# Two-layer trunk with sparse attention, a delta-rule layer and squared-ReLU MLPs

A Trainium2 kernel in Tile, and a series of changes to it. Each change is traced through the code, then its result is given.

The kernel runs a sparse-attention layer and a delta-rule layer, each followed by a squared-ReLU MLP, over two halves of 512 tokens. Weight chunks go from DRAM into `raw`, are split into a high and a low F32R tile in the rings `W`, `WM` and a few temporary ones, and `mm3` multiplies them on TensorE in three matmuls per step. Each MLP half is a generator, `mlp_half`, which yields after every projection and every accumulated output tile, so that other code can interleave with it. PSUM is split into eight banks under the tags of `BANKS`, first for the even layer and then, in a new pool, for the odd one. Tile places the semaphores and slots; a tile waits until earlier tiles in its slot are released, and tiles of one tag are first written in code order.

## The inputs

The reference program's inputs, by name, type and shape:

~~~text
x: float32 [1, 1024, 1024]
mix_norm: float32 [2, 1024]
mlp_norm: float32 [2, 1024]
w_ff1: float32 [2, 1024, 4096]
w_ff2: float32 [2, 4096, 1024]
ev_w_in: float32 [1, 1024, 1736]
ev_kv_norm: float32 [1, 128]
ev_w_uk: float32 [1, 128, 64]
ev_w_uv: float32 [1, 128, 64]
ev_pool_w: float32 [1, 4, 128, 128]
ev_pool_scale: float32 [1, 512]
ev_w_out: float32 [1, 1024, 1024]
od_w_in: float32 [1, 1024, 4112]
od_conv_w: float32 [1, 4, 3072]
od_a_log: float32 [1, 8]
od_dt_bias: float32 [1, 8]
od_o_norm: float32 [1, 128]
od_w_out: float32 [1, 1024, 1024]
final_norm: float32 [1024]
~~~

## The kernel

This version passes the check below. Parts that the changes do not touch are left out, as marked.

~~~python
from collections import deque
from contextlib import ExitStack
from itertools import chain
import numpy as np
import concourse.bass as bass
import concourse.tile as tile
from concourse import mybir
from concourse._compat import with_exitstack
F32 = mybir.dt.float32
F32R = mybir.dt.float32r
BF16 = mybir.dt.bfloat16
I32 = mybir.dt.int32
U32 = mybir.dt.uint32
U16 = mybir.dt.uint16
AF = mybir.ActivationFunctionType
OP = mybir.AluOpType
P = 128
D = 1024
L = 1024
HL = 512
KT = D // P
NH = 8
EPS = 1e-6
NEG = -1e30
FF = 4096
T_COLS, T_ROWS = 5.6, 1.4
TOPK = 256
LEVELS = (2, 4, 8, 16, 32, 64)
STAGGER = 8
EARLY = 60
FILL = (6.6, 4.8)
BANKS = {"even": {"g": 2, "o": 1, "t": 5}, "odd": {"g": 2, "o": 1, "d": 2, "t": 3}}
C_ID, C_ONE = 0, P
C_ALL = P + 2
C_SWAP, C_CAUS = 0, P
C_WSEL = 3 * P
C_CNT = C_WSEL + 8
C_EVEN = C_CNT + 64
C_TRI, C_DM, C_LM, C_M1, C_I32, C_LV = 0, P, 2 * P, 3 * P, 3 * P + 32, 3 * P + 64
C_ODD = C_LV + 16 * 4
R_MIX = 0
R_MLP = 16
R_FIN = 32
R_PSC = 40
R_KVN = 44
R_ON = 45
R_CONV = 46
R_ALOG = R_CONV + 96
R_DT = R_ALOG + 8
R_N = R_DT + 8
def const_tables():
# ... lines 52 to 74 left out
    sel = (r % 32 == np.arange(8)[None, :]).astype(np.float32)
    return {"ca": c, "ce": e, "co": o, "cs": sel}
def rope_table():
    inv = np.float32(10000.0) ** (-np.arange(0, 64, 2, dtype=np.float32) / np.float32(64))
    ang = np.arange(L, dtype=np.float32)[:, None] * inv[None, :].astype(np.float32)
    p = np.arange(P)
    cos = np.cos(ang).T[p % 32]
    sin = np.sin(ang).T[p % 32] * np.where((p % 64) < 32, -1.0, 1.0).astype(np.float32)[:, None]
    t = np.stack([cos, sin], axis=1).astype(np.float32)
    return np.ascontiguousarray(t.reshape(P, 2, 2, HL).transpose(2, 0, 1, 3).reshape(2, P, 2 * HL))
KEYS = ["ckv", "kiwi"] + [("qi", p) for p in range(4)]
EVEN_A = KEYS + [("u", 0), ("u", 1), ("u", 2), ("q", 0), ("u", 3), ("q", 1), ("q", 2), ("q", 3)]
EVEN_B = KEYS[:2] + list(chain(*((("u", p), ("qi", p)) for p in range(4))))
def urgent(n):
    def wrap(f):
        def inner(self, *args, **kw):
            with self.tc.high_priority(offset=n):
                return f(self, *args, **kw)
        return inner
    return wrap
class Ring:
    def __init__(self, pool, name, n, cols, usual=None):
        self.pool, self.name, self.n, self.cols, self.usual = pool, name, n, cols, usual or cols
        self.count = 0
    def get(self, dtype=F32, cols=None):
        c = cols or self.usual
        self.count += 1
        assert c * mybir.dt.size(dtype) <= 4 * self.cols
        return self.pool.tile([P, c], dtype, name=self.name, tag=self.name, bufs=self.n)
    def parts(self):
        return self.get(F32R)
class Trunk:
    def __init__(self, ctx, tc, I, out):
        self.tc, self.nc, self.I, self.out = tc, tc.nc, I, out
        nc = self.nc
        self.stack = ctx
        cp = self.pool("consts")
        self.sm = self.pool("small", 2)
        nc.scalar.preload_act_table_set("exp_and_others")
        self.ca = cp.tile([P, C_ALL], F32, name="ca")
        self.prm = cp.tile([P, R_N], F32, name="prm")
        self.ident, self.ones = self.ca[:, C_ID:C_ID + P], self.ca[:, C_ONE:C_ONE + 2]
        wp = self.pool("weights")
        self.W, self.WM, self.raw = Ring(wp, "w", 6, 512), Ring(wp, "wm", 4, 512), Ring(wp, "raw", 2, 512)
        mp = self.pool("common")
        self.X, self.Y, self.T = Ring(mp, "x", 8, 1024), Ring(mp, "y", 4, 1024), Ring(mp, "temps", 5, 528, 512)
        self.H = [Ring(mp, f"h{n}", 8, 512) for n in range(2)]
        self.background, self.masked, self.pace = [], {0, 1}, 3
    def pool(self, name, bufs=1, stack=None, side=None):
        return (stack or self.stack).enter_context(
            self.tc.tile_pool(name=name, bufs=bufs, side=side, reuse_waits="tile"))
    def c(self, at, n=P):
        return self.cx[:, at:at + n]
    def banks(self, name, stack):
        self.n_banks = BANKS[name]
        self.ps = stack.enter_context(self.tc.tile_pool(name=f"psum {name}", bufs=1, space=bass.MemoryType.PSUM,
                                                        reuse_waits="tile"))
    def bank(self, tag="t"):
        tag = tag if tag in self.n_banks else "t"
        return self.ps.tile([P, 512], F32, name=f"ps_{tag}", tag=tag, bufs=self.n_banks[tag])
    def small(self, n, name, bufs=2):
        return self.sm.tile([P, n], F32, name=name, tag=name, bufs=bufs)
    def copy(self, out, in_):
        self.nc.scalar.activation(out, in_, AF.Copy)
    def rest(self, lo, full, hi, pool=True):
        eng = self.nc.gpsimd if pool else self.nc.vector
        eng.tensor_tensor(lo, full, hi.bitcast(F32), op=OP.subtract)
    def split(self, out, full, pool=True):
        self.copy(out[:, 0:512], full)
        self.rest(out[:, 512:1024], full, out[:, 0:512], pool)
    def plan(self, **streams):
        self.queue = {n: deque(t) for n, t in streams.items()}
        self.ready = {n: deque() for n in streams}
        self.rings, self.ahead, self.loaded = {}, {}, dict.fromkeys(streams, 0)
        for n in streams:
            self.room(n, self.WM if n == "m" else self.W)
    def room(self, st, *rings, ahead=None):
        self.rings[st] = rings
        self.ahead[st] = sum(r.n // 2 for r in set(rings)) - 1 if ahead is None else ahead
    def prefetch(self, st, n):
        nc = self.nc
        while self.queue[st] and len(self.ready[st]) < n:
            key, src, cols = self.queue[st].popleft()
            rings = self.rings[st]
            ring = rings[self.loaded[st] % len(rings)]
            self.loaded[st] += 1
            hi, lo = ring.get(F32R)[:, :cols], ring.get(F32R)[:, :cols]
            full = self.raw.get()[:, :cols]
            nc.sync.dma_start(full, src)
            self.copy(hi, full)
            self.rest(lo, full, hi)
            self.ready[st].append((key, hi, lo, ring))
    def chunk(self, key, st="a"):
        self.prefetch(st, 1)
        k, hi, lo, _ = self.ready[st].popleft()
        assert k == key, (k, key)
        self.prefetch(st, self.ahead[st])
        return hi, lo
    def columns(self, key, st="a", cols=P):
        for n in range(2):
            yield [t.rearrange("p (k c) -> p k c", k=KT // 2) for t in self.chunk((key, n), st)]
    def tick(self, n=1):
        for _ in range(n):
            for g in list(self.background):
                if self.step_background(g) is self:
                    self.background.remove(g)
    @urgent(50)
    def step_background(self, g):
        return next(g, self)
    def drain(self):
        while self.background:
            self.tick()
    def mm3(self, ps, wh, wl, xh, xl, start, stop):
        mm = self.nc.tensor.matmul
        mm(ps, wh, xh, start=start, stop=False)
        mm(ps, wh, xl, start=False, stop=False)
        mm(ps, wl, xh, start=False, stop=stop)
    def project(self, key, x, cols=P, tag="g", st="a"):
        ps = self.bank(tag)
        for n, w in enumerate(self.columns(key, st, cols)):
            for j in range(KT // 2):
                k = n * KT // 2 + j
                self.mm3(ps[:cols], w[0][:, j], w[1][:, j], x[k][:, 0:512], x[k][:, 512:1024], k == 0, k == KT - 1)
        self.tick(self.pace)
        return ps
    def rsqrt(self, m, n, out=None):
        v = self.nc.vector
        y = self.small(n, "rs_y") if out is None else out
        t = self.small(n, "rs_t")
        v.tensor_scalar(t.bitcast(I32), m.bitcast(I32), 1, None, op0=OP.logical_shift_right)
        v.tensor_scalar(y.bitcast(I32), t.bitcast(I32), -1, 0x5F3759DF, op0=OP.mult, op1=OP.add)
        for _ in range(3):
            v.scalar_tensor_tensor(t, y, -0.5, y, op0=OP.mult, op1=OP.mult)
            v.tensor_tensor(t, t, m, op=OP.mult)
            v.scalar_tensor_tensor(y, t, 1.5, y, op0=OP.add, op1=OP.mult)
        return y
    def over_partitions(self, cols):
        ps = self.bank()
        for c in range(4):
            self.nc.tensor.transpose(ps[:, c * P:(c + 1) * P], cols[:, c:c + 1].to_broadcast([P, P]), self.ident)
        return ps
    def rstd(self, sq, n):
        return self.over_partitions(self.rstd_cols(sq, n))
    def rstd_cols(self, sq, n, out=None):
        nc = self.nc
        ps = self.bank()
        for c in range(4):
            nc.tensor.matmul(ps[:, 2 * c:2 * c + 2], sq[:, c * P:(c + 1) * P], self.ones[:, 0:2], start=True, stop=True)
        m = self.small(4, "rs_m")
        nc.vector.tensor_scalar(m, ps[:, :8].rearrange("p (c x) -> p c x", x=2)[:, :, 0], 1.0 / n, EPS,
                                op0=OP.mult, op1=OP.add)
        return self.rsqrt(m, 4, out)
    def norm_scale(self, h):
        return self.rstd(self.squares(h), D)
    def squares(self, h):
        acc = None
        for t in h:
            acc = self.add_square(acc, t)
        return acc
    def add_square(self, acc, t):
        sq = self.T.get()
        self.nc.scalar.activation(sq, t, AF.Square)
        if acc is None:
            return sq
        self.nc.vector.tensor_tensor(acc, acc, sq, op=OP.add)
        return acc
    def norm(self, h, gain, ring=None):
        return self.normed(h, gain, self.norm_scale(h), ring)
    def normed(self, h, gain, r, ring=None):
        x = []
        for k in range(KT):
            f = self.T.get()
            self.nc.vector.scalar_tensor_tensor(f, h[k], self.prm[:, gain + k:gain + k + 1], r, op0=OP.mult, op1=OP.mult)
            s = (ring or self.X).parts()
            self.split(s, f, k % 2 == 0)
            x.append(s)
        return x
    def rotate(self, p, ps2, s, p_in_psum=False):
        nc = self.nc
        cos, sin = self.ropes[s][:, 0:512], self.ropes[s][:, 512:1024]
        t1, r = self.T.get(), self.T.get()
        (nc.vector if p_in_psum else nc.gpsimd).tensor_tensor(t1, p, cos, op=OP.mult)
        nc.vector.tensor_tensor(r, ps2, sin, op=OP.mult)
        nc.vector.tensor_tensor(r, r, t1, op=OP.add)
        return r
    def key_stacks(self, r, ring):
        s = ring.parts()
        self.split(s, r, False)
        return s
# ... lines 264 to 274 left out
    def scores(self, q, j, keys, n, i):
        out = []
        for c in range(i // 4 + 1):
            w = min(512, (i + 1) * P - c * 512)
            ps = self.bank()
            lhs = q[:, n * 512 + j * P:n * 512 + (j + 1) * P]
            for v in range(2):
                self.nc.tensor.matmul(ps[:, :w], lhs, keys[c][:, v * 512:v * 512 + w], start=v == 0, stop=v == 1)
            out.append((c * 512, w, ps))
        return out
    def gained(self, h, k, x):
        nc = self.nc
        f, gain = self.T.get(), self.prm[:, R_MIX + k:R_MIX + k + 1]
        nc.vector.tensor_scalar(f, h[k], gain, None, op0=OP.mult)
        t = self.X.parts()
        nc.scalar.activation(t[:, 0:512], h[k], AF.Copy, scale=gain)
        self.rest(t[:, 512:1024], f, t[:, 0:512], k % 2 == 0)
        x.append(t)
    def even_scales(self, acc):
        r = self.rstd_cols(acc, D, self.small(4, "even_r"))
        n8 = self.small(4, "even_n8")
        self.nc.vector.tensor_scalar(n8, r, -0.125, None, op0=OP.mult)
        r8 = self.small(4, "even_r8")
        self.nc.vector.tensor_scalar(r8, r, 0.125, None, op0=OP.mult)
        self.scales.append((r, n8, r8))
# ... lines 300 to 336 left out
    def even_second(self):
        nc = self.nc
        hs = []
        for k in range(0, KT, 2):
            t = self.PB.get().rearrange("p (k t) -> p k t", k=2)
            nc.sync.dma_start(t, self.I["xt"][k * P:(k + 2) * P, HL:L].rearrange("(k p) t -> p k t", k=2))
            hs += [t[:, 0], t[:, 1]]
        self.even_scales(self.squares(hs))
        return hs
# ... lines 346 to 389 left out
    def swapped(self, ps):
        pc = self.A.get()
        self.copy(pc, ps)
        ps2 = self.A.get()
        for at in range(0, P, 32):
            self.nc.sync.dma_start(ps2[at:at + 32], pc[at ^ 32:(at ^ 32) + 32])
        return pc, ps2
    def even_index(self, s, p, ps):
        pc = self.swapped(ps)
        yield
        self.qis.append(self.query_stacks(pc, s, self.Y))
        if s == 0:
            yield
            for _ in self.index_scores(s, p):
                pass
# ... lines 405 to 435 left out
    def even_query(self, s, p, ps):
        pc = self.swapped(ps)
        yield
        self.qs[s].append(self.query_stacks(pc, s, self.Q))
# ... lines 440 to 475 left out
    def even_steps(self, s, x, keys, first=()):
        first = deque(first)
        late = {"ckv": self.even_latent, "kiwi": self.even_index_keys, "qi": self.even_index, "u": self.even_pool,
                "q": self.even_query}
        for key in keys:
            name, *n = [key] if isinstance(key, str) else key
            ps = first.popleft() if first else self.project(key, x, 72 if name == "kiwi" else P)
            g = late[name](s, *n, ps)
            next(g)
            self.step_late()
            self.late.append(g)
            yield
    def step_late(self):
        for g in list(self.late):
            if next(g, self) is self:
                self.late.remove(g)
    def topk(self, blocks, nv):
        nc = self.nc
        v = nc.vector
        G = len(blocks)
# ... lines 496 to 503 left out
        def count(g, th, op, of=None):
            v.tensor_scalar(junk[:, :size[g]], sc[g] if of is None else of, th, 0.0, op0=op, op1=OP.add,
                            accum_out=col(cnt, g))
        def halves(g):
            return sc[g].bitcast(U16).rearrange("p (n two) -> p n two", two=2)
        def turn(g):
            v.tensor_scalar(sc[g], sc[g], col(sg, g), None, op0=OP.mult)
# ... lines 511 to 569 left out
    def probs(self, i, par, q, ring, total):
# ... lines 571 to 575 left out
        for n, (at, wd, pb) in enumerate(banks):
            bias = self.c(C_CAUS + (1 - i) * P, nk * P) if i < 2 else self.mask[i][:, at:at + wd]
            nc.vector.tensor_tensor_reduce(pr[:, at:at + wd], pb[:, :wd], bias, 1.0, NEG,
                                           op0=OP.add, op1=OP.max, accum_out=mx[:, n:n + 1])
        nm = mx[:, 2:3]
        n8, r8 = (t[:, i % 4:i % 4 + 1] for t in self.scales[i // 4][1:])
        if len(banks) == 2:
            nc.vector.scalar_tensor_tensor(nm, mx[:, 0:1], mx[:, 1:2], n8, op0=OP.max, op1=OP.mult)
        else:
            nc.vector.tensor_scalar(nm, mx[:, 0:1], n8, None, op0=OP.mult)
        nc.scalar.activation(pr[:, :nk * P], pr[:, :nk * P], AF.Exp, bias=nm, scale=r8, accum_out=total)
        return pr
    def values(self, i, prs, out):
        nc = self.nc
        nk = i + 1
        for at in range(0, nk, 4):
            n = min(4, nk - at)
            pts = []
            for pr in prs:
                pt, t = self.bank(), self.A.get()
                for kb in range(n):
                    nc.tensor.transpose(pt[:, kb * P:(kb + 1) * P], pr[:, (at + kb) * P:(at + kb + 1) * P], self.ident)
                if pts:
                    nc.vector.tensor_copy(t[:, :n * P], pt[:, :n * P])
                else:
                    self.copy(t[:, :n * P], pt[:, :n * P])
                pts.append(t)
# ... lines 603 to 607 left out
    def attend(self, blocks, qs, ring, ya):
        nc = self.nc
        units = [(p, i) for p in range(4) for i in blocks]
        ready, at = deque(), {}
        for unit in units + [None]:
            if unit:
                p, i = unit
                while i not in self.masked or len(qs) <= p:
                    yield
                if p not in at:
                    at[p] = self.bank("o"), self.small(8, "sums", bufs=3), None
                n, prs = i % 4, []
                for par in range(2):
                    prs.append(self.probs(i, par, qs[p], ring, at[p][1][:, 2 * n + par:2 * n + par + 1]))
                    yield
                ready.append((*unit, n, prs))
                if n == 3:
                    at[p] = *at[p][:2], self.T.get()
                    nc.vector.reciprocal(at[p][1], at[p][1])
                    bc = at[p][2].rearrange("p (n c) -> p n c", n=8), at[p][1][:, :, None].to_broadcast([P, 8, 64])
                    self.copy(*bc)
            if unit is None or len(ready) > 1:
                p, i, n, prs = ready.popleft()
                po, _, f = at[p]
                self.values(i, prs, po[:, n * P:(n + 1) * P])
                if n == 3:
                    rc = self.bank()
                    for c in range(4):
                        nc.tensor.transpose(rc[:, c * P:(c + 1) * P], f[:, c * P:(c + 1) * P], self.ident)
                    self.copy(f, rc)
                    nc.vector.tensor_tensor(f, po, f, op=OP.mult)
                    y = self.Q.parts()
                    self.split(y, f)
                    ya.append(y)
    def even_out(self, s, ya, yb, ring):
        nc = self.nc
        y = []
        for b in yb:
            t = ring.parts()
            self.split(t, b)
            y.append(t)
        yield
        y = ya + y
        for m in range(KT):
            if s == 0:
                h = self.h[0][m]
            else:
                h = self.h[1][m] = self.H[1].get()
                nc.sync.dma_start(h, self.I["xt"][m * P:(m + 1) * P, HL:L])
            ps = self.bank("g")
            for n, w in enumerate(self.columns(("eo", m))):
                for j in range(KT // 2):
                    k = (KT // 2 * n + j + KT // 2) % KT
                    self.mm3(ps, w[0][:, j], w[1][:, j], y[k][:, 0:512], y[k][:, 512:1024], n + j == 0,
                             n == 1 and j == KT // 2 - 1)
            nc.vector.tensor_tensor(h, ps, h, op=OP.add)
            yield
    @urgent(100)
    def squared(self, ps, ring):
        nc = self.nc
        r, y = self.T.get(), ring.parts()
        nc.scalar.activation(r, ps, AF.Relu)
        nc.scalar.activation(y[:, 0:512], r, AF.Square)
        nc.vector.tensor_tensor(r, r, r, op=OP.mult)
        self.rest(y[:, 512:1024], r, y[:, 0:512], False)
        return y
    def accumulate(self, key, st, a, s, chunks=range(4)):
        nc = self.nc
        for c in chunks:
            w = [t.rearrange("p (n c) -> p n c", n=2) for t in self.chunk((key, c), st)]
            for m in (2 * c, 2 * c + 1):
                ps, cs = self.bank("d"), slice(m % 2 * P, (m % 2 + 1) * P)
                for n in range(2):
                    self.mm3(ps, w[0][:, n, cs], w[1][:, n, cs], a[n][:, 0:512], a[n][:, 512:1024], n == 0, n == 1)
                h = self.h[s][m]
                nc.vector.tensor_tensor(h, ps, h, op=OP.add)
                yield T_ROWS
    def mlp_order(self):
        for g in range(FF // 256 + 1):
            for n in range(2):
                yield (g if g < FF // 256 else None), n, g - 1, (2 * n, 2 * n + 1)
    def mlp_half(self, l, s, x, ring):
        a = {}
        for g, n, before, chunks in self.mlp_order():
            if g is not None:
                ps = self.project(("f1", l, 2 * g + n), x, st="m")
                if n == 0:
                    a[g] = [self.squared(ps, ring)]
                yield T_COLS
            if before >= 0:
                yield from self.accumulate(("f2", l, before), "m", a[before], s, chunks)
            if g is not None and n == 1:
                a[g].append(self.squared(ps, ring))
    def mlp_units(self, l):
        out = []
        for g, n, before, chunks in self.mlp_order():
            if g is not None:
                out += [((("f1", l, 2 * g + n), c), self.I["w1"][l, 2 * g + n][:, c * 512:(c + 1) * 512], 512)
                        for c in range(2)]
            if before >= 0:
                out += [((("f2", l, before), c), self.I["w2"][l, before, c], 512) for c in chunks]
        return out
    def silu(self, y):
        t = self.T.get()
        self.nc.scalar.activation(t, y, AF.Tanh)
        self.nc.vector.scalar_tensor_tensor(y, t, 1.0, y, op0=OP.add, op1=OP.mult)
    def odd_gates(self, x, grow):
        nc = self.nc
        v = nc.vector
        ps = self.bank("g")
        for k in range(KT):
            wh, wl = self.wba_h[:, k * 16:(k + 1) * 16], self.wba_l[:, k * 16:(k + 1) * 16]
            self.mm3(ps[:16], wh, wl, x[k][:, 0:512], x[k][:, 512:1024], k == 0, k == KT - 1)
        rows = self.T.get()
        self.copy(rows[:16], ps[:16])
        pt = self.bank()
        for c in range(4):
            nc.tensor.transpose(pt[:, c * 16:(c + 1) * 16], rows[:16, c * P:(c + 1) * P], self.ident[:16, :16])
# ... lines 726 to 735 left out
        nc.scalar.activation(sm["u"], sm["u"], AF.Ln, bias=self.ones[:, 0:1])
        v.scalar_tensor_tensor(sm["t"], sm["t"], 0.0, sm["u"], op0=OP.max, op1=OP.add)
        v.scalar_tensor_tensor(v3["g"], v3["t"], -1.0, self.ealog[:, None, :].to_broadcast([P, 4, 8]),
                               op0=OP.mult, op1=OP.mult)
        pg = self.bank()
        nc.tensor.matmul(pg[:, 0:32], self.c(C_TRI), sm["g"], start=True, stop=True)
        nc.tensor.matmul(pg[:, 32:64], self.ones[:, 0:1].to_broadcast([P, P]), sm["g"], start=True, stop=True)
        v.tensor_copy(sm["gc"], pg[:, 0:32])
        v.tensor_copy(sm["gl"], pg[:, 32:64])
        nc.scalar.activation(sm["egl"], sm["gl"], AF.Exp)
        v.tensor_tensor(sm["kdec"], sm["gl"], sm["gc"], op=OP.subtract)
        nc.scalar.activation(sm["kdec"], sm["kdec"], AF.Exp)
        pr = self.bank()
        for c in range(4):
            nc.tensor.transpose(pr[:8, c * P:(c + 1) * P], sm["gc"][:, c * 8:(c + 1) * 8], self.ident)
# ... lines 751 to 778 left out
    def odd_head(self, s, h, q, k, v, z, G, ys):
        nc = self.nc
        ve, te, ac = nc.vector, nc.tensor, nc.scalar
        C, O = self.C, self.O
# ... lines 783 to 871 left out
        for lv in LEVELS[4:]:
            y, ys_ = self.C2.get(), range(0, P, 2 * lv)
            py, pz = self.bank(), self.bank()
            for a in ys_:
                lo, up = slice(a, a + lv), slice(a + lv, a + 2 * lv)
                at_ = lambda t, c: t[lo, c * lv:(c + 1) * lv]
                r4 = lambda ap: ap.rearrange("p (c n) -> p c n", c=4)
                for c in chunks:
                    x_ = xxc[up, c * 32:(c + 1) * 32] if lv == 32 else xx[up, c * P + a + lv:c * P + a + 2 * lv]
                    te.matmul(at_(py, c), lm[up, c * P + a:c * P + a + lv], x_, start=True, stop=True)
                self.copy(y[lo, :4 * lv], py[lo, :4 * lv])
                for c in chunks:
                    x_ = xtc[lo, c * 32:(c + 1) * 32] if lv == 32 else xt[lo, c * P + a:c * P + a + lv]
                    te.matmul(at_(pz, c), x_, at_(y, c), start=True, stop=True)
                ve.tensor_scalar(r3(xx)[lo, :, up], r4(pz[lo, :4 * lv]), -1.0, None, op0=OP.mult)
                if lv == 32 and a == 0:
                    ve.transpose(r3(xt)[up, :, lo], r3(xx)[lo, :, up])
            yield
        S = self.state[:, h * P:(h + 1) * P]
        po = self.bank("o")
        for c in chunks:
            first = s == 0 and c == 0
            r, n = vb[:, cs(c)], O["vn"].get()
            p1 = self.bank()
            if not first:
                te.matmul(p1[:, :P], k[:, cs(c)], S, start=True, stop=True)
                ve.scalar_tensor_tensor(r, p1[:, :P], ns[:, c:c + 1], r, op0=OP.mult, op1=OP.add)
            te.matmul(p1[:, P:2 * P], xx[:, cs(c)], r, start=True, stop=True)
            self.copy(n, p1[:, P:2 * P])
            if not first:
                te.matmul(po[:, cs(c)], q[:, cs(c)], S, start=True, stop=False)
            te.matmul(po[:, cs(c)], at[:, cs(c)], n, start=first, stop=True)
            if s == 0 or c < 3:
                p2 = p1[:, 2 * P:3 * P]
                te.matmul(p2, kd[:, cs(c)], n, start=True, stop=True)
                if first:
                    ve.tensor_copy(S, p2)
                else:
                    ve.scalar_tensor_tensor(S, S, G["egl"][:, c, h:h + 1], p2, op0=OP.mult, op1=OP.add)
            yield
        self.live -= 2
        on = C.get()
        for c in chunks:
            ac.activation(on[:, cs(c)], po[:, cs(c)], AF.Square, accum_out=oss[:, c:c + 1])
        ve.scalar_tensor_tensor(orr, oss, 1.0 / P, ssq, op0=OP.mult, op1=OP.add)
        orr = self.rsqrt(orr, 4)
        ve.tensor_tensor(r3(on), r3(po), bc(orr), op=OP.mult)
        yield
        pt = self.bank()
        for c in chunks:
            te.transpose(pt[:, cs(c)], on[:, cs(c)], self.ident)
        ve.scalar_tensor_tensor(on, pt, self.prm[:, R_ON:R_ON + 1], z, op0=OP.mult, op1=OP.mult)
        self.live -= 1
        y = self.YH[h % 2].parts()
        self.split(y, on, False)
        ys[s, h] = y
    def odd_heads(self, x, fills):
# ... lines 929 to 931 left out
        def project(i):
            s, h = seq[i]
            if h == 0 and s == 1:
                x[s] = self.normed(self.h[s], R_MIX + 8, self.norm_scale(self.h[s]))
                yield
            t = []
            for n in range(4):
                while self.live == self.Q.n:
                    yield
                t.append(self.odd_project(s, h, n, x[s]))
                yield
                if h == 0 and n == 1:
                    G[s] = self.odd_gates(x[s], self.grow)
                    yield
            qkvz[i] = t
        def output(s, h):
            for _ in range(5):
                yield
            a = [ys.pop((s, h - 1 + n)) for n in range(2)]
            yield from self.accumulate(("oo", s, h // 2), "o", a, s)
            written[s] += 1
        def head(i):
            s, h = seq[i]
            yield from self.odd_head(s, h, *qkvz.pop(i), G[s], ys)
            if h % 2:
                outs.append(output(s, h))
        def step(gen):
            return next(gen, self) is not self
        self.live = 0
        for _ in chain(project(0), project(1)):
            pass
        ahead, nxt, fill, due = None, 2, fills[0](), 0.0
        above = False
        active, started, done, age = [], 0, 0, 0
        while done < len(seq) or outs:
            if started in qkvz and (not active or (len(active) < 3 and age >= STAGGER)):
                active.append(head(started))
                started, age = started + 1, 0
            age += 1
            for g in list(active):
                if not step(g):
                    active.remove(g)
                    done += 1
            for _ in range(2):
                if outs and not step(outs[0]):
                    outs.popleft()
            if not above and fill is None and written[0] == NH // 2:
                fill, due, above = fills[1](), 0.0, True
            if fill:
                due += FILL[above]
                while fill and due > 0:
                    t = next(fill, None)
                    if t is None:
                        fill = None
                    else:
                        due -= t
            if ahead is None and nxt < len(seq) and nxt < done + 3:
                if seq[nxt] == (1, 0) and fill:
                    for _ in fill:
                        pass
                    fill = None
                ahead, nxt = project(nxt), nxt + 1
            if ahead and not step(ahead):
                ahead = None
        self.room("m", self.WM)
        while any(t[3] is not self.WM for t in self.ready["m"]):
            next(fill)
        return fill
    def odd_units(self):
        I = self.I
        seq = [(s, h) for s in range(2) for h in range(NH)]
        return ([((("oi", s, h, n), c), I["woi"][n * 8 + h][:, c * 512:(c + 1) * 512], 512)
                 for s, h in seq for n in range(4) for c in range(2)],
                [((("oo", s, p), c), I["woo"][p, c], 512) for s in range(2) for p in range(NH // 2) for c in range(4)])
    def even_units(self):
        I = self.I
# ... lines 1008 to 1014 left out
            out += [(t[1 - n][0][:1] + (n,), *t[1 - n][1:]) for n in range(2)]
        first = EVEN_A.copy()
        first.insert(first.index(("u", 0)) + 3, "pool")
        second = EVEN_B.copy()
        second.insert(second.index(("u", 0)) + 3, "pool")
        return list(chain(*(u[k] for k in first + second))) + out + list(chain(*(u["q", p] for p in range(4)))) + out
    def even(self):
        nc, I = self.nc, self.I
        take = lambda g, n=1: [next(g, None) for _ in range(n)]
        with ExitStack() as st:
            ep = self.pool("even", stack=st, side="left")
            self.mask = {i: ep.tile([P, (i + 1) * P], BF16, name=f"mask{i}") for i in range(2, KT)}
            self.KS, self.VA = Ring(ep, "keys", 2, 1024), Ring(ep, "values", 2, 256)
            self.Q, self.A = Ring(ep, "q", 4, 1024), Ring(ep, "at", 4, 512)
            self.PB, self.rb = Ring(ep, "probs", 4, 1024), ep.tile([P, 512], F32, name="rb")
            we = Ring(ep, "we", 4, 512)
            self.room("a", self.W, we, self.W, we, self.W)
            self.kst, self.vau, self.kis, self.ropes = [], [], [], []
            st2 = st.enter_context(ExitStack())
            tp = self.pool("topk", stack=st2, side="right")
            self.JK = Ring(tp, "junk", 2, 512)
            self.score = {i: tp.tile([P, (i + 1) * P], F32, name=f"score{i}") for i in range(4, KT)}
            ya, self.yb, self.qs, self.wis, self.late = [], [[], []], [[], []], [], []
            with ExitStack() as st3:
                pp = self.pool("even project", stack=st3, side="right")
                self.cx = pp.tile([P, C_EVEN], F32, name="ce")
                self.uhist = pp.tile([P, 64], F32, name="uhist")
                self.KI, self.RO = Ring(pp, "ki", 2, 1024), Ring(pp, "rope", 1, 1024)
                self.wkv = pp.tile([P, 320], F32, name="wkv")
                self.scales, self.qis = [], []
                x, first = self.even_first()
                nc.sync.dma_start(self.wkv, I["wkv"])
# ... lines 1047 to 1056 left out
                    take(att, 3)
                    take(scores)
                while self.late:
                    take(att, 3)
                    take(scores)
                    self.step_late()
                for _ in att:
                    take(scores)
                acc, done = None, 0
                for _ in self.even_out(0, ya, self.yb[0], self.PB):
                    if done:
                        acc = self.add_square(acc, self.h[0][done - 1])
                    done += 1
                    take(scores)
                self.x0 = self.rb
                for n, _ in enumerate(self.even_steps(1, x, [("q", p) for p in range(4)])):
                    if n == 0:
                        acc = self.rstd_cols(acc, D)
                    if n == 1:
                        self.copy(self.x0, self.over_partitions(acc))
                    if n == 3:
                        self.x0 = self.normed(self.h[0], R_MLP, self.x0)
                        break
                    take(scores, 2)
                self.step_late()
                for _ in scores:
                    pass
            wp = self.pool("early", stack=st, side="left")
            self.room("m", self.WM, Ring(wp, "wme", 4, 512))
            fill = self.mlp_half(0, 0, self.x0, self.Y)
            taken = 0
            def more(n):
                nonlocal taken
                while n and taken < EARLY:
                    next(fill)
                    n, taken = n - 1, taken + 1
                    if taken == EARLY - 8:
                        self.room("m", self.WM)
            more(12)
            while self.background:
                more(2)
                self.tick(1)
            st2.close()
            with ExitStack() as st2:
                pb = Ring(self.pool("attend1", stack=st2, side="right"), "probs1", 4, 1024)
                ya = []
                for _ in self.attend(range(4, 8), self.qs[1], pb, ya):
                    more(2)
                more(EARLY)
            self.room("a", self.W)
            for _ in self.even_out(1, ya, self.yb[1], self.PB):
                pass
        return fill
    def odd(self, x, fills):
        nc, I = self.nc, self.I
        with ExitStack() as st:
            op = self.pool("odd", stack=st)
            self.Q, self.C, self.C2 = Ring(op, "qkvz", 10, 512), Ring(op, "delta", 3, 512), Ring(op, "dy", 2, 256)
            self.YH = [Ring(op, "yh", 1, 1024), self.Y]
            self.O = {n: Ring(op, n, 2, 512) for n in ("kd", "vb", "at", "lm")}
            self.O.update({n: Ring(op, n, 2, 128) for n in ("xtc", "xxc")})
            self.room("m", self.WM, self.WM, Ring(op, "wmo", 2, 512))
            self.room("a", self.W, ahead=1)
            self.room("o", self.W, ahead=0)
            self.O["vn"] = Ring(op, "vn", 3, 128)
            self.xx, self.xt = [op.tile([P, 512], F32, name=f"xx{k}") for k in range(2)], op.tile([P, 512], F32, name="xt")
            for t in self.xx + [self.xt]:
                nc.gpsimd.memset(t, 0.0)
            self.cx = op.tile([P, C_ODD], F32, name="co")
            nc.sync.dma_start(self.cx, I["co"])
            self.ealog = op.tile([P, 8], F32, name="ealog")
            nc.scalar.activation(self.ealog, self.prm[:, R_ALOG:R_ALOG + 8], AF.Exp)
            wr = self.T.get(cols=128)
            nc.sync.dma_start(wr, I["wba"])
            self.wba_h, self.wba_l = (op.tile([P, 128], F32R, name=f"wba{n}") for n in range(2))
            self.copy(self.wba_h, wr)
            self.rest(self.wba_l, wr, self.wba_h)
            self.conv = op.tile([P, 96], F32, name="conv")
            nc.vector.tensor_scalar(self.conv, self.prm[:, R_CONV:R_CONV + 96], 0.5, None, op0=OP.mult)
            self.chist = op.tile([P, 72], F32, name="chist")
            self.state = op.tile([P, 1024], F32, name="state")
            self.grow = op.tile([40, 512], F32R, name="grow")
            self.sel = op.tile([40, 8], F32R, name="sel")
            t = self.T.get()
            nc.sync.dma_start(t[:40, 0:8], I["cs"])
            self.copy(self.sel, t[:40, 0:8])
            nc.scalar.activation(self.grow, self.cx[:40, 0:512], AF.Copy, scale=0.0)
            return self.odd_heads(x, fills)
    def finish(self, s):
        nc = self.nc
        r = self.norm_scale(self.h[s])
        for k in range(KT):
            o = self.T.get()
            nc.vector.scalar_tensor_tensor(o, self.h[s][k], self.prm[:, R_FIN + k:R_FIN + k + 1], r,
                                           op0=OP.mult, op1=OP.mult)
            nc.sync.dma_start(self.out[k * P:(k + 1) * P, s * HL:(s + 1) * HL], o)
    def alone(self, fill, name, after):
        with ExitStack() as st:
            self.room("m", self.WM, Ring(self.pool(name, stack=st), f"wm {name}", 6, 512))
            while len(self.queue["m"]) > after + 8:
                next(fill)
            self.room("m", self.WM)
            for _ in fill:
                pass
    def run(self):
        a, b = self.odd_units()
        m = [self.mlp_units(l) for l in range(2)]
        self.plan(a=self.even_units() + a, o=b, m=m[0] + m[0] + m[1] + m[1])
        self.h = [[None] * KT, [None] * KT]
        with ExitStack() as st:
            self.banks("even", st)
            fill = self.even()
        self.banks("odd", self.stack)
        XB = Ring(self.pool("second"), "xb", 8, 1024)
        self.alone(fill, "below", 3 * len(m[0]))
        x = self.normed(self.h[1], R_MLP, self.norm_scale(self.h[1]), XB)
        below = lambda: self.mlp_half(0, 1, x, self.Y)
        above = lambda: self.mlp_half(1, 0, self.normed(self.h[0], R_MLP + 8, self.norm_scale(self.h[0]), XB), self.Y)
        fill = self.odd(self.norm(self.h[0], R_MIX + 8), [below, above])
        x = self.normed(self.h[1], R_MLP + 8, self.norm_scale(self.h[1]))
        for _ in fill:
            pass
        self.finish(0)
        self.alone(self.mlp_half(1, 1, x, self.Y), "above", 0)
        self.finish(1)
def layouts(x, mix_norm, mlp_norm, w_ff1, w_ff2, ev_w_in, ev_kv_norm, ev_w_uk, ev_w_uv, ev_pool_w, ev_pool_scale,
            ev_w_out, od_w_in, od_conv_w, od_a_log, od_dt_bias, od_o_norm, od_w_out, final_norm):
    c = np.ascontiguousarray
    def tiles(w):
        k, n = w.shape
        return c(w.reshape(k // P, P, n // P, P).transpose(2, 1, 0, 3).reshape(n // P, P, k))
    def rows(w, n):
        return c(w.reshape(KT, P, n).transpose(1, 0, 2).reshape(P, KT * n))
    def pairs(w):
        return c(w.reshape(-1, 2, P, 4, 256).transpose(0, 3, 2, 1, 4).reshape(-1, 4, P, 512))
# ... lines 1192 to 1207 left out
def trunk(ctx: ExitStack, tc: tile.TileContext, I, out):
    Trunk(ctx, tc, I, out).run()
def kernel(**inputs):
    import concourse.bacc as bacc
    from concourse.bass_utils import run_bass_kernel_spmd
    nc = bacc.Bacc("TRN2", target_bir_lowering=False, num_devices=1, dynamic_dma_scratch_size=1024)
    arrays, I = {}, {}
    for name, a in layouts(**{k: np.asarray(v) for k, v in inputs.items()}).items():
        arrays[f"in_{name}_dram"] = a
        I[name] = nc.dram_tensor(f"in_{name}_dram", a.shape, mybir.dt.from_np(a.dtype), kind="ExternalInput").ap()
    out = nc.dram_tensor("out_0_dram", (D, L), F32, kind="ExternalOutput").ap()
    with tile.TileContext(nc) as tc:
        trunk(tc, I, out)
    r = run_bass_kernel_spmd(nc, [arrays], core_ids=[0])
    return np.ascontiguousarray(r.results[0]["out_0_dram"].T)[None]
~~~

## The check

Each version is built for the chip and then run in the instruction-level simulator with its race detector on. The run must end, and the outputs must be finite and agree with the reference within bounds. A version can fail by a data race (a PSUM bank conflict among them), a semaphore race, a deadlock, NaN or inf, wrong values, a read of memory that it has not written, or a refusal by the build. The simulator fills memory that was never written with NaN and refuses most reads of bytes that still belong to an earlier tile. Tile gives a tile its slot at its first write; tiles of one tag take their slots in the order in which the code first writes them, while other ready work may be reordered; a deadlock over slots is found when the kernel is built.

## Change 1, to the kernel above

~~~diff
--- before.py
+++ after.py
@@ -1027,8 +1027,7 @@
             self.KS, self.VA = Ring(ep, "keys", 2, 1024), Ring(ep, "values", 2, 256)
             self.Q, self.A = Ring(ep, "q", 4, 1024), Ring(ep, "at", 4, 512)
             self.PB, self.rb = Ring(ep, "probs", 4, 1024), ep.tile([P, 512], F32, name="rb")
-            we = Ring(ep, "we", 4, 512)
-            self.room("a", self.W, we, self.W, we, self.W)
+            self.room("a", self.W, self.WM, self.W, self.WM, self.W)
             self.kst, self.vau, self.kis, self.ropes = [], [], [], []
             st2 = st.enter_context(ExitStack())
             tp = self.pool("topk", stack=st2, side="right")
@@ -1069,6 +1068,7 @@
                     done += 1
                     take(scores)
                 self.x0 = self.rb
+                self.room("a", self.W)
                 for n, _ in enumerate(self.even_steps(1, x, [("q", p) for p in range(4)])):
                     if n == 0:
                         acc = self.rstd_cols(acc, D)
~~~

The change removes the `we` ring, lets stream "a" alternate between `self.W` and `self.WM`, and returns it to `self.W` alone before the second half's query projections. Two things are to be checked: whether every stream "a" chunk held in `WM` is consumed in code before `mlp_half` first loads stream "m" into that ring, and whether the chunks in use and in `ready["a"]` fit the slots of each ring.

`self.room("a", self.W)` now stands before `self.even_steps(1, x, [("q", p) for p in range(4)])`. At that line `ready["a"]` holds at most four chunks, because the earlier `room` set `ahead` to 3 + 2 - 1 = 4. Each `project` takes two chunks through `columns`, so the four query projections take eight. The four old ones go with the first two projections, and everything loaded meanwhile goes to `W`. The `break` at `n == 3` follows the fourth projection, and `fill = self.mlp_half(0, 0, self.x0, self.Y)` comes later, so no stream "a" chunk is left in `WM` by then.

The ring is `rings[self.loaded[st] % len(rings)]` with five entries, so any five consecutive chunks put three in `W` and two in `WM`. One in use and four ahead make six tiles for six slots and four for four. Except while the pool chunk, kept in `self.pw`, is in use, chunk i + 4, loaded when chunk i is popped, follows chunk i - 1 in its slots, whose matmuls are already issued. After the switch `ahead` is 2, so three chunks fill the six `W` slots. Every wait points at earlier code, except for loads made while the pool chunk is in use, which wait for matmuls on chunks loaded earlier.

Verdict: it passes the check.

Result: the version passed the check.

## Change 2, to the kernel above

~~~diff
--- before.py
+++ after.py
@@ -27,7 +27,7 @@
 TOPK = 256
 LEVELS = (2, 4, 8, 16, 32, 64)
 STAGGER = 8
-EARLY = 60
+EARLY = 63
 FILL = (6.6, 4.8)
 BANKS = {"even": {"g": 2, "o": 1, "t": 5}, "odd": {"g": 2, "o": 1, "d": 2, "t": 3}}
 C_ID, C_ONE = 0, P
~~~

The change raises `EARLY` from 60 to 63, so three more steps of the first `mlp_half` are taken inside `even`, and `room("m", self.WM)` comes three steps later. Two things are to be checked: whether every `wme` chunk is consumed before the "early" pool closes, and whether whatever `mlp_half` holds when suspended after step 63 can safely cross from the even PSUM pool to the odd one.

`mlp_half` yields twice for `g` = 0 and ten times for each `g` from 1 to 15, so `g` = 6 covers steps 53 to 62. `self.room("m", self.WM)` now comes after step 55, when chunks 0 to 46 have been popped. With `ahead` at 2 + 2 - 1 = 3, chunks 47, 48 and 49 are ready, and the odd ones, 47 and 49, lie in `wme`. Steps 56 and 57 use chunk 47, and the projection of step 58 uses 48 and 49. Later loads go to `WM`. `more(EARLY)` takes all 63 steps before the "early" pool closes, so no `wme` chunk outlives it.

On resuming after step 62, `a[g].append(self.squared(ps, ring))` runs for `g` = 6. Then `g` = 7, `n` = 0 is projected and squared before the yield of step 63. No `ps` and no `r` is pending there. What is held lies in pools that stay open: `a[6]` and one tile of `a[7]`, three of four `Y` slots; `x0` in `X`; one chunk ahead in `WM`. Nothing in PSUM crosses to the odd pool.

Verdict: it passes the check.

Result: the version passed the check.

## Change 3, to the kernel above

~~~diff
--- before.py
+++ after.py
@@ -1115,7 +1115,7 @@
             self.YH = [Ring(op, "yh", 1, 1024), self.Y]
             self.O = {n: Ring(op, n, 2, 512) for n in ("kd", "vb", "at", "lm")}
             self.O.update({n: Ring(op, n, 2, 128) for n in ("xtc", "xxc")})
-            self.room("m", self.WM, self.WM, Ring(op, "wmo", 2, 512))
+            self.room("m", self.WM)
             self.room("a", self.W, ahead=1)
             self.room("o", self.W, ahead=0)
             self.O["vn"] = Ring(op, "vn", 3, 128)
@@ -1153,6 +1153,7 @@
     def alone(self, fill, name, after):
         with ExitStack() as st:
             self.room("m", self.WM, Ring(self.pool(name, stack=st), f"wm {name}", 6, 512))
+            self.solo = True
             while len(self.queue["m"]) > after + 8:
                 next(fill)
             self.room("m", self.WM)
~~~

The change drops the `wmo` ring, so stream "m" runs on `self.WM` alone inside `odd`, and sets an attribute `self.solo` in `alone`. Two things are to be checked: whether the four `WM` slots hold the chunk in use and the one loaded ahead without a circular wait, and whether the closing loop of `odd_heads` still leaves no "m" chunk in a ring whose pool closes.

`room("m", self.WM)` sets `ahead` to 4 // 2 - 1 = 1. A chunk is two tiles, `hi` and `lo`, so the chunk in use and the one ahead take exactly the four slots. When chunk i is popped, `prefetch` loads chunk i + 1 into the slots of chunk i - 1. The matmuls of chunk i - 1 are issued before that pop: `columns` resumes only after the caller's loop over `j`, and `accumulate` issues both values of `m` before its next `chunk`. A load in `WM`, and the `raw` tile that feeds it, therefore waits only for earlier code, also across a yield.

The closing loop of `odd_heads` runs `while any(t[3] is not self.WM for t in self.ready["m"])`. `alone` switches to `WM` while chunks of its own half are still queued and then exhausts `fill`, so its temporary ring is empty before `odd` starts. Every chunk loaded in `odd` carries `WM`, from the pool "weights", which stays open. The loop ends at once. `self.solo = True` sets a Python attribute and issues no instruction; `accumulate` here still asks for `self.bank("d")`.

Verdict: it passes the check.

Result: the version passed the check.

## Change 4, on top of change 1

~~~diff
--- before.py
+++ after.py
@@ -115,11 +115,11 @@
         self.prm = cp.tile([P, R_N], F32, name="prm")
         self.ident, self.ones = self.ca[:, C_ID:C_ID + P], self.ca[:, C_ONE:C_ONE + 2]
         wp = self.pool("weights")
-        self.W, self.WM, self.raw = Ring(wp, "w", 6, 512), Ring(wp, "wm", 4, 512), Ring(wp, "raw", 2, 512)
+        self.W, self.WM, self.raw = Ring(wp, "w", 6, 512), Ring(wp, "wm", 4, 512), Ring(wp, "raw", 4, 512)
         mp = self.pool("common")
         self.X, self.Y, self.T = Ring(mp, "x", 8, 1024), Ring(mp, "y", 4, 1024), Ring(mp, "temps", 5, 528, 512)
         self.H = [Ring(mp, f"h{n}", 8, 512) for n in range(2)]
-        self.background, self.masked, self.pace = [], {0, 1}, 3
+        self.background, self.masked, self.pace, self.solo = [], {0, 1}, 3, False
     def pool(self, name, bufs=1, stack=None, side=None):
         return (stack or self.stack).enter_context(
             self.tc.tile_pool(name=name, bufs=bufs, side=side, reuse_waits="tile"))
@@ -662,21 +662,21 @@
                              n == 1 and j == KT // 2 - 1)
             nc.vector.tensor_tensor(h, ps, h, op=OP.add)
             yield
-    @urgent(100)
     def squared(self, ps, ring):
         nc = self.nc
         r, y = self.T.get(), ring.parts()
-        nc.scalar.activation(r, ps, AF.Relu)
-        nc.scalar.activation(y[:, 0:512], r, AF.Square)
-        nc.vector.tensor_tensor(r, r, r, op=OP.mult)
-        self.rest(y[:, 512:1024], r, y[:, 0:512], False)
+        with self.tc.high_priority(offset=100):
+            nc.scalar.activation(r, ps, AF.Relu)
+            nc.scalar.activation(y[:, 0:512], r, AF.Square)
+        nc.vector.scalar_tensor_tensor(ps, ps, 0.0, r, op0=OP.max, op1=OP.mult)
+        self.rest(y[:, 512:1024], ps, y[:, 0:512], False)
         return y
     def accumulate(self, key, st, a, s, chunks=range(4)):
         nc = self.nc
         for c in chunks:
             w = [t.rearrange("p (n c) -> p n c", n=2) for t in self.chunk((key, c), st)]
             for m in (2 * c, 2 * c + 1):
-                ps, cs = self.bank("d"), slice(m % 2 * P, (m % 2 + 1) * P)
+                ps, cs = self.bank("t" if self.solo and m % 2 else "d"), slice(m % 2 * P, (m % 2 + 1) * P)
                 for n in range(2):
                     self.mm3(ps, w[0][:, n, cs], w[1][:, n, cs], a[n][:, 0:512], a[n][:, 512:1024], n == 0, n == 1)
                 h = self.h[s][m]
@@ -958,10 +958,11 @@
         def step(gen):
             return next(gen, self) is not self
         self.live = 0
+        ahead, nxt, fill, due, above = None, 2, fills[0](), 0.0, False
+        for _ in range(6):
+            next(fill)
         for _ in chain(project(0), project(1)):
-            pass
-        ahead, nxt, fill, due = None, 2, fills[0](), 0.0
-        above = False
+            next(fill)
         active, started, done, age = [], 0, 0, 0
         while done < len(seq) or outs:
             if started in qkvz and (not active or (len(active) < 3 and age >= STAGGER)):
@@ -1103,7 +1104,6 @@
                 for _ in self.attend(range(4, 8), self.qs[1], pb, ya):
                     more(2)
                 more(EARLY)
-            self.room("a", self.W)
             for _ in self.even_out(1, ya, self.yb[1], self.PB):
                 pass
         return fill
@@ -1115,7 +1115,7 @@
             self.YH = [Ring(op, "yh", 1, 1024), self.Y]
             self.O = {n: Ring(op, n, 2, 512) for n in ("kd", "vb", "at", "lm")}
             self.O.update({n: Ring(op, n, 2, 128) for n in ("xtc", "xxc")})
-            self.room("m", self.WM, self.WM, Ring(op, "wmo", 2, 512))
+            self.room("m", self.WM)
             self.room("a", self.W, ahead=1)
             self.room("o", self.W, ahead=0)
             self.O["vn"] = Ring(op, "vn", 3, 128)
@@ -1153,11 +1153,13 @@
     def alone(self, fill, name, after):
         with ExitStack() as st:
             self.room("m", self.WM, Ring(self.pool(name, stack=st), f"wm {name}", 6, 512))
+            self.solo = True
             while len(self.queue["m"]) > after + 8:
                 next(fill)
             self.room("m", self.WM)
             for _ in fill:
                 pass
+            self.solo = False
     def run(self):
         a, b = self.odd_units()
         m = [self.mlp_units(l) for l in range(2)]
@@ -1168,8 +1170,8 @@
             fill = self.even()
         self.banks("odd", self.stack)
         XB = Ring(self.pool("second"), "xb", 8, 1024)
+        x = self.normed(self.h[1], R_MLP, self.norm_scale(self.h[1]), XB)
         self.alone(fill, "below", 3 * len(m[0]))
-        x = self.normed(self.h[1], R_MLP, self.norm_scale(self.h[1]), XB)
         below = lambda: self.mlp_half(0, 1, x, self.Y)
         above = lambda: self.mlp_half(1, 0, self.normed(self.h[0], R_MLP + 8, self.norm_scale(self.h[0]), XB), self.Y)
         fill = self.odd(self.norm(self.h[0], R_MIX + 8), [below, above])
~~~

The change deepens `raw`, makes `squared` overwrite `ps`, adds solo banks, drops `wmo`, starts the odd fill earlier, and computes the second half's norm before `alone`. Two things are to be checked: whether the `bank()` and `T` tiles of that norm get slots without waiting on later code in the suspended `mlp_half`, and whether the fill steps among the first projections leave enough `g` banks.

`EARLY = 60` suspends `mlp_half` inside `g` = 6, which covers steps 53 to 62. Step 58 filled an even-pool `g` bank, `ps`; its `squared` stands after step 62. Chunk 3 of `("f2", 0, 5)` waits in `WM`. The norm now comes first in code. Its "t" banks belong to the odd pool, which takes over the same eight banks and stands behind `ps`. `ps` waits for `squared`. The `r` of `squared` is a `T` tile, first written after the norm's eight `f`. Each `f` reads the norm's bank. The circle is closed.

In `alone`, chunk 3 keeps two `WM` slots, since its matmuls need odd-pool banks too, and the next projection's chunk keeps the other two. The third `WM` load's `hi` gets no slot. Behind it the four `raw` slots and the six of "wm below" fill up.

The fill steps in `odd_heads` do not decide: six steps end inside `accumulate` with no `g` bank held, and `mlp_half` keeps at most one of two across a yield. That code follows `alone`, so the circle is met first.

Verdict: it deadlocks.

Result: the version deadlocked.

~~~text
DeadlockException: Deadlock detected!
Tile wm_6468 (needed by I-6472, InstActivation from kernel.py::138) is waiting for a slot of tag 'wm' (without tag= or offset=, a tile's tag is its name) of pool 'weights' (bufs=4); all of that tag's slots are held by wm_4811, wm_4812, wm_6456, wm_6457.
Tile raw_6592 (needed by I-6593, InstDMACopy from kernel.py::163) is waiting for a slot of tag 'raw' (without tag= or offset=, a tile's tag is its name) of pool 'weights' (bufs=4); all of that tag's slots are held by raw_6470, raw_6505, raw_6547, raw_6569.
[cut]
~~~

## Change 5, on top of change 1

~~~diff
--- before.py
+++ after.py
@@ -115,11 +115,11 @@
         self.prm = cp.tile([P, R_N], F32, name="prm")
         self.ident, self.ones = self.ca[:, C_ID:C_ID + P], self.ca[:, C_ONE:C_ONE + 2]
         wp = self.pool("weights")
-        self.W, self.WM, self.raw = Ring(wp, "w", 6, 512), Ring(wp, "wm", 4, 512), Ring(wp, "raw", 2, 512)
+        self.W, self.WM, self.raw = Ring(wp, "w", 6, 512), Ring(wp, "wm", 4, 512), Ring(wp, "raw", 4, 512)
         mp = self.pool("common")
         self.X, self.Y, self.T = Ring(mp, "x", 8, 1024), Ring(mp, "y", 4, 1024), Ring(mp, "temps", 5, 528, 512)
         self.H = [Ring(mp, f"h{n}", 8, 512) for n in range(2)]
-        self.background, self.masked, self.pace = [], {0, 1}, 3
+        self.background, self.masked, self.pace, self.solo = [], {0, 1}, 3, False
     def pool(self, name, bufs=1, stack=None, side=None):
         return (stack or self.stack).enter_context(
             self.tc.tile_pool(name=name, bufs=bufs, side=side, reuse_waits="tile"))
@@ -662,21 +662,21 @@
                              n == 1 and j == KT // 2 - 1)
             nc.vector.tensor_tensor(h, ps, h, op=OP.add)
             yield
-    @urgent(100)
     def squared(self, ps, ring):
         nc = self.nc
         r, y = self.T.get(), ring.parts()
-        nc.scalar.activation(r, ps, AF.Relu)
-        nc.scalar.activation(y[:, 0:512], r, AF.Square)
-        nc.vector.tensor_tensor(r, r, r, op=OP.mult)
-        self.rest(y[:, 512:1024], r, y[:, 0:512], False)
+        with self.tc.high_priority(offset=100):
+            nc.scalar.activation(r, ps, AF.Relu)
+            nc.scalar.activation(y[:, 0:512], r, AF.Square)
+        nc.vector.scalar_tensor_tensor(ps, ps, 0.0, r, op0=OP.max, op1=OP.mult)
+        self.rest(y[:, 512:1024], ps, y[:, 0:512], False)
         return y
     def accumulate(self, key, st, a, s, chunks=range(4)):
         nc = self.nc
         for c in chunks:
             w = [t.rearrange("p (n c) -> p n c", n=2) for t in self.chunk((key, c), st)]
             for m in (2 * c, 2 * c + 1):
-                ps, cs = self.bank("d"), slice(m % 2 * P, (m % 2 + 1) * P)
+                ps, cs = self.bank("t" if self.solo and m % 2 else "d"), slice(m % 2 * P, (m % 2 + 1) * P)
                 for n in range(2):
                     self.mm3(ps, w[0][:, n, cs], w[1][:, n, cs], a[n][:, 0:512], a[n][:, 512:1024], n == 0, n == 1)
                 h = self.h[s][m]
@@ -1103,7 +1103,6 @@
                 for _ in self.attend(range(4, 8), self.qs[1], pb, ya):
                     more(2)
                 more(EARLY)
-            self.room("a", self.W)
             for _ in self.even_out(1, ya, self.yb[1], self.PB):
                 pass
         return fill
@@ -1115,7 +1114,7 @@
             self.YH = [Ring(op, "yh", 1, 1024), self.Y]
             self.O = {n: Ring(op, n, 2, 512) for n in ("kd", "vb", "at", "lm")}
             self.O.update({n: Ring(op, n, 2, 128) for n in ("xtc", "xxc")})
-            self.room("m", self.WM, self.WM, Ring(op, "wmo", 2, 512))
+            self.room("m", self.WM)
             self.room("a", self.W, ahead=1)
             self.room("o", self.W, ahead=0)
             self.O["vn"] = Ring(op, "vn", 3, 128)
@@ -1153,11 +1152,13 @@
     def alone(self, fill, name, after):
         with ExitStack() as st:
             self.room("m", self.WM, Ring(self.pool(name, stack=st), f"wm {name}", 6, 512))
+            self.solo = True
             while len(self.queue["m"]) > after + 8:
                 next(fill)
             self.room("m", self.WM)
             for _ in fill:
                 pass
+            self.solo = False
     def run(self):
         a, b = self.odd_units()
         m = [self.mlp_units(l) for l in range(2)]
~~~

The change deepens `raw`, makes `squared` form its product in `ps` with priority on the activations only, alternates `accumulate` between "d" and "t" banks in `alone`, and drops `wmo` and a repeated `room` call. Two things are to be checked: whether `ps` is overwritten only after the Relu has read it, and whether the "t" banks in `alone` can be granted while `mlp_half` still holds an even-pool `ps`.

`nc.scalar.activation(r, ps, AF.Relu)` writes `r`, and `nc.vector.scalar_tensor_tensor(ps, ps, 0.0, r, op0=OP.max, op1=OP.mult)` reads `r`, so the write into `ps` follows the Relu by a true dependency, whatever the priorities. Only one of its tensor inputs lies in PSUM, which is what the Trainium skill (PSUM — Partial Sum Buffer) allows VectorE, and the output is fp32. `rest` is called with `False` and stays on VectorE. The value is the same relu squared.

At step 60, inside `g` = 6, `mlp_half` holds the even-pool `ps` of step 58. In `alone`, tiles 6 and 7 of chunk 3 ask for "d" and "t" banks before `squared` is issued. `squared` needs neither: its `ps` was filled by matmuls issued in `even`, its `r` follows only `T` tiles of `even`, and its `y` is the fourth `Y` tile beside two of `a[5]` and one of `a[6]`. It runs, `ps` is released, and the odd banks are granted. With `wmo` gone, the four `WM` slots hold one chunk in use and one ahead, each load following a chunk already multiplied.

Verdict: it passes the check.

Result: the version passed the check.

## Change 6, to the kernel above

~~~diff
--- before.py
+++ after.py
@@ -1158,6 +1158,7 @@
             self.room("m", self.WM)
             for _ in fill:
                 pass
+            self.solo = False
     def run(self):
         a, b = self.odd_units()
         m = [self.mlp_units(l) for l in range(2)]
@@ -1168,8 +1169,8 @@
             fill = self.even()
         self.banks("odd", self.stack)
         XB = Ring(self.pool("second"), "xb", 8, 1024)
+        x = self.normed(self.h[1], R_MLP, self.norm_scale(self.h[1]), XB)
         self.alone(fill, "below", 3 * len(m[0]))
-        x = self.normed(self.h[1], R_MLP, self.norm_scale(self.h[1]), XB)
         below = lambda: self.mlp_half(0, 1, x, self.Y)
         above = lambda: self.mlp_half(1, 0, self.normed(self.h[0], R_MLP + 8, self.norm_scale(self.h[0]), XB), self.Y)
         fill = self.odd(self.norm(self.h[0], R_MIX + 8), [below, above])
~~~

The change computes `x`, the normed second half in `XB`, before `alone` finishes the first half's MLP, and clears an attribute `self.solo` afterwards. Two things are to be checked: whether `h[1]` is final at that point and untouched by the remaining fill, and whether the norm's PSUM and `T` tiles can get slots without waiting on a `squared` call that the code issues later.

`even_out(1, ya, self.yb[1], self.PB)` finishes with `nc.vector.tensor_tensor(h, ps, h, op=OP.add)` on all eight tiles of `h[1]`, before the norm in code. The remaining `fill` is `mlp_half(0, 0, ...)`, whose `accumulate` writes `self.h[0]`. So `h[1]` is final there and stays untouched.

`EARLY = 60` stops `mlp_half` inside `g` = 6, steps 53 to 62. The projection of step 58 left `ps` in an even-pool `g` bank, and `squared(ps, ring)` is issued after step 62. The odd pool takes over the same eight banks, so the norm's "t" banks stand behind that `ps`. `ps` waits for `squared`, whose `r` is a `T` tile. `T` tiles are first written in code order, so `r` comes after the norm's eight `f`, and each `f` reads the norm's bank.

In `alone`, chunk 3 of `("f2", 0, 5)` keeps two of the four `WM` slots, because its matmuls need odd-pool banks, and the next projection's chunk keeps two. The `hi` of the third `WM` load finds no slot, and both `raw` slots fill with loads meant for `WM`. Nothing can move.

Verdict: it deadlocks.

Result: the version deadlocked.

~~~text
DeadlockException: Deadlock detected!
Tile wm_6468 (needed by I-6472, InstActivation from kernel.py::138) is waiting for a slot of tag 'wm' (without tag= or offset=, a tile's tag is its name) of pool 'weights' (bufs=4); all of that tag's slots are held by wm_4823, wm_4824, wm_6456, wm_6457.
Tile raw_6523 (needed by I-6524, InstDMACopy from kernel.py::163) is waiting for a slot of tag 'raw' (without tag= or offset=, a tile's tag is its name) of pool 'weights' (bufs=2); all of that tag's slots are held by raw_6470, raw_6505.
If the tiles on a line above must be live at the same time, raise bufs= for their tag or give some of them another tag.
  line 1220, in kernel: with tile.TileContext(nc) as tc:
~~~

## Change 7, to the kernel above

~~~diff
--- before.py
+++ after.py
@@ -662,7 +662,6 @@
                              n == 1 and j == KT // 2 - 1)
             nc.vector.tensor_tensor(h, ps, h, op=OP.add)
             yield
-    @urgent(100)
     def squared(self, ps, ring):
         nc = self.nc
         r, y = self.T.get(), ring.parts()
~~~

The change removes the `@urgent(100)` decorator from `squared`, so its four instructions are scheduled at ordinary priority. Two things are to be checked: whether the slots for `r`, `y` and the `g` bank are all freed by work that does not depend on that priority, and whether the in-place square of `r` stays ordered after the Square activation that reads it.

`squared` takes `r` from `T` (five slots) and `y` from `Y` (four). Its own `rest` is the last reader of `r`, and the Relu is the only reader of `ps`. When `a[g][0]` is allocated, `a[g-1]` holds two `Y` tiles and every matmul on `a[g-2]` is already issued. `a[g][1]` comes after all of `a[g-1]`'s accumulations in code. So `mlp_half` needs at most three `Y` slots by earlier code, four with work in flight. At step 60, where `ps` crosses to the odd pool, three are held and the fourth serves `squared`, which asks for no odd bank. A priority picks among ready instructions; the first writes of each tag keep code order, and every release above is issued whichever is picked first.

`nc.scalar.activation(y[:, 0:512], r, AF.Square)` reads `r`, and `nc.vector.tensor_tensor(r, r, r, op=OP.mult)` then overwrites it on another engine. Tile records that write after read from the access history and makes VectorE wait for the activation. `rest` in turn reads both results. Neither edge came from the decorator.

Verdict: it passes the check.

Result: the version passed the check.

## Change 8, on top of change 5

~~~diff
--- before.py
+++ after.py
@@ -27,7 +27,7 @@
 TOPK = 256
 LEVELS = (2, 4, 8, 16, 32, 64)
 STAGGER = 8
-EARLY = 60
+EARLY = 63
 FILL = (6.6, 4.8)
 BANKS = {"even": {"g": 2, "o": 1, "t": 5}, "odd": {"g": 2, "o": 1, "d": 2, "t": 3}}
 C_ID, C_ONE = 0, P
@@ -958,10 +958,11 @@
         def step(gen):
             return next(gen, self) is not self
         self.live = 0
+        ahead, nxt, fill, due, above = None, 2, fills[0](), 0.0, False
+        for _ in range(6):
+            next(fill)
         for _ in chain(project(0), project(1)):
-            pass
-        ahead, nxt, fill, due = None, 2, fills[0](), 0.0
-        above = False
+            next(fill)
         active, started, done, age = [], 0, 0, 0
         while done < len(seq) or outs:
             if started in qkvz and (not active or (len(active) < 3 and age >= STAGGER)):
@@ -1169,8 +1170,8 @@
             fill = self.even()
         self.banks("odd", self.stack)
         XB = Ring(self.pool("second"), "xb", 8, 1024)
+        x = self.normed(self.h[1], R_MLP, self.norm_scale(self.h[1]), XB)
         self.alone(fill, "below", 3 * len(m[0]))
-        x = self.normed(self.h[1], R_MLP, self.norm_scale(self.h[1]), XB)
         below = lambda: self.mlp_half(0, 1, x, self.Y)
         above = lambda: self.mlp_half(1, 0, self.normed(self.h[0], R_MLP + 8, self.norm_scale(self.h[0]), XB), self.Y)
         fill = self.odd(self.norm(self.h[0], R_MIX + 8), [below, above])
~~~

The change raises `EARLY` to 63, computes the second half's norm before `alone`, and steps the odd fill six times before, and then throughout, the first two head projections. Two things are to be checked: whether no tile the suspended `mlp_half` holds must be released by later code before that norm can run, and whether the early fill steps and projections share `g` banks, `T` and `raw` without a circular wait.

With two yields for `g` = 0 and ten for each `g` from 1 to 15, step 63 is the first of `g` = 7. The `squared` left over from `g` = 6 and the projection and `squared` of `g` = 7, `n` = 0 are all issued before that yield. The suspended generator holds three of four `Y` slots, `x0` in `X` and one chunk ahead in `WM`, but no PSUM bank and no `T` tile. The norm's two "t" banks and its `T` tiles therefore wait only for work already issued. `h[1]` is final after `even_out(1, ...)`.

The six early steps end inside `accumulate`, with no PSUM bank and no `T` tile pending. Steps 8 to 12 keep one of the two `g` banks for the later `squared`; the other is left to the projections, and `odd_gates` empties its own with `self.copy(rows[:16], ps[:16])`. The `r` of `squared` dies within that call, so no `T` tile of the fill spans a yield. A stream "m" load takes the `WM` slots of the chunk before the current one, already multiplied, so its `raw` tile frees by earlier code. The fill has 160 steps, so these calls do not exhaust it.

Verdict: it passes the check.

Result: the version passed the check.
